# A change to a kernel

A Trainium2 kernel in Tile. Each change is traced through the code before it is run; then its result is given, and at the end why.

## The inputs

From the reference program:

~~~python
D_MODEL = 1024
BATCH = 1
SEQ = 1024
DEPTH = 1
GRID_W = 64
CTX_LEN = 256
EPS = 1e-6
RG_WIDTH = D_MODEL
RG_BLOCKS = 16
RG_BLOCK = RG_WIDTH // RG_BLOCKS
RG_C = 8.0
CONV_W = 4
CONV_PAD_LEFT = 2
ML_WIDTH = D_MODEL
ML_HEADS = 4
ML_HEAD_DIM = ML_WIDTH // ML_HEADS
ML_QKV_BLOCK = 4
ML_CHUNK = 64
N_IN = 2 * RG_WIDTH + 2 * ML_WIDTH + 2 * D_MODEL
D_FF = int(math.ceil(8 * D_MODEL / 3 / 256)) * 256
kernel_name = "hybrid_rglru_mlstm_dit_block"
~~~

The reference program's inputs, by name, type and shape:

~~~text
x: float32 [1, 1024, 1024]
c: float32 [1, 1024]
ctx: float32 [1, 256, 1024]
c_ctx: float32 [1024]
w_mod: float32 [1, 1024, 6144]
b_mod: float32 [1, 6144]
norm1_g: float32 [1, 1024]
norm2_g: float32 [1, 1024]
w_in: float32 [1, 1024, 6144]
rg_conv_w: float32 [1, 4, 1024]
rg_conv_b: float32 [1, 1024]
rg_wa: float32 [1, 2, 16, 64, 64]
rg_ba: float32 [1, 2, 1024]
rg_wx: float32 [1, 2, 16, 64, 64]
rg_bx: float32 [1, 2, 1024]
rg_lambda: float32 [1, 2, 1024]
ml_conv_w: float32 [1, 4, 1024]
ml_conv_b: float32 [1, 1024]
ml_wq: float32 [1, 256, 4, 4]
ml_wk: float32 [1, 256, 4, 4]
ml_wv: float32 [1, 256, 4, 4]
ml_wi: float32 [1, 2, 3072, 4]
ml_bi: float32 [1, 2, 4]
ml_wf: float32 [1, 2, 3072, 4]
ml_bf: float32 [1, 2, 4]
ml_norm_g: float32 [1, 1024]
ml_skip: float32 [1, 1024]
w_branch_rg: float32 [1, 1024, 1024]
w_branch_ml: float32 [1, 1024, 1024]
w_out: float32 [1, 1024, 1024]
w_ffn_in: float32 [1, 1024, 5632]
w_ffn_out: float32 [1, 2816, 1024]
final_norm_g: float32 [1024]
~~~

## The kernel

This version passes the check below. Parts that the changes do not touch are left out, as marked.

~~~python
from contextlib import ExitStack
import concourse.bass as bass
import concourse.tile as tile
from concourse import mybir
from concourse._compat import with_exitstack
F32 = mybir.dt.float32
F32R = mybir.dt.float32r
AF = mybir.ActivationFunctionType
ALU = mybir.AluOpType
PSUM = bass.MemoryType.PSUM
DRAM = bass.MemoryType.DRAM
D = 1024
T = 1024
TC = 256
KT = 8
EPS = 1e-6
NFF = 22
LP = 1284
XL = 1287
LAT = 259
NH = 4
NEG = -1e30
AHEAD = 3
EARLY = 8
KEEP = 4
MPP = 4
ENG4 = {mybir.EngineType.PE, mybir.EngineType.Activation, mybir.EngineType.DVE, mybir.EngineType.Pool}
VEC = {}
# ... lines 29 to 33 left out
NVEC = _o
@with_exitstack
def hybrid_block(ctx, tc, xT, ctxT, vec, gbias, wmod, wmt, win, wbr, wbm, wo, wfi, wfo, qkvt, wif, rgw,
                 ident_d, masks_d, sel_d, gsel_d, outT, dbg=None):
    nc = tc.nc
    def pool(name, bufs=1, space=None):
        kw = {} if space is None else {"space": space}
        if space is not DRAM:
            kw["reuse_waits"] = "tile"
        return tc.tile_pool(name=name, bufs=bufs, **kw)
    cp = ctx.enter_context(pool("const"))
    wp = ctx.enter_context(pool("wts"))
    ap = ctx.enter_context(pool("acts"))
    dp = ctx.enter_context(pool("dram", space=DRAM))
    vt = cp.tile([128, NVEC], F32, name="vt")
    nc.sync.dma_start(vt, vec)
    def V(name, i=0, n=1):
        o = VEC[name][0] + i
        return vt[:, o:o + n]
    ident = cp.tile([128, 128], F32, name="ident")
    sel = cp.tile([128, 2], F32, name="sel")
    ones = cp.tile([128, 128], F32, name="ones")
    nc.gpsimd.memset(ones, 1.0)
    modc = cp.tile([128, 48, 2], F32, name="modc")
    a1 = cp.tile([128, KT, 2], F32, name="a1")
    a2 = cp.tile([128, KT], F32, name="a2")
    g1q = cp.tile([128, KT], F32, name="g1q")
    g2h = cp.tile([128, KT], F32, name="g2h")
    s2 = cp.tile([128, KT, 32], F32, name="s2")
    sp = cp.tile([128, 16], F32, name="sp")
    nsp = cp.tile([128, 16], F32, name="nsp")
    skh = cp.tile([128, KT], F32, name="skh")
    s_xm = dp.tile([KT, 128, LP], F32, name="s_xm")
    s_G = dp.tile([128, KT, 128], F32, name="s_G")
    s_v = dp.tile([KT, 128, 10, 128], F32, name="s_v")
    s_y = dp.tile([2, KT, 128, T], F32, name="s_y")
    s_g = dp.tile([2, KT, 128, T], F32, name="s_g")
    s_xs = dp.tile([KT, 128, T], F32, name="s_xs")
    s_h = dp.tile([NFF, 128, T], F32, name="s_h")
    s_e = dp.tile([EARLY, 2, 128, 512], F32, name="s_e")
    s_s = dp.tile([1, T], F32, name="s_s")
    s_row = dp.tile([2, 2, 10, NH, 128], F32, name="s_row")
    def load_split(src, pl=None, tag="w", bufs=2, late=False):
        pl = wp if pl is None else pl
        r = wp.tile([128, KT, 128], F32, tag="wr", name="wr", bufs=3)
        nc.sync.dma_start(r, src)
        h = pl.tile([128, KT, 128], F32R, tag=tag + "h", name="wh", bufs=bufs)
        nc.gpsimd.tensor_scalar(h, r, 1.0, 0.0, op0=ALU.mult, op1=ALU.add)
        l = pl.tile([128, KT, 128], F32R, tag=tag + "l", name="wl", bufs=bufs)
        def low():
            nc.vector.tensor_tensor(l, r, h.bitcast(F32), op=ALU.subtract)
        if late:
            return h, l, low, r
        low()
        return h, l
    def gemm(w, movs, ks=range(KT), k0=0, k1=KT - 1):
        wh, wl = w[:2]
        for k in ks:
            f, e = k == k0, k == k1
            for o, h, l in movs:
                nc.tensor.matmul(o, lhsT=wh[:, k], rhs=h(k), start=f, stop=False)
            for o, h, l in movs:
                nc.tensor.matmul(o, lhsT=wh[:, k], rhs=l(k), start=False, stop=False)
            for o, h, l in movs:
                nc.tensor.matmul(o, lhsT=wl[:, k], rhs=h(k), start=False, stop=e)
    def at(h, k, sl):
        return h[k][:, sl] if isinstance(h, list) else h[:, k, sl]
    sls = [slice(0, 512), slice(512, 1024)]
    def halves(ps, h, l):
        return [(ps[:, t], (lambda k, t=t: at(h, k, sls[t])), (lambda k, t=t: at(l, k, sls[t]))) for t in range(2)]
    def act_pool():
        return (ap.tile([128, KT, T], F32R, tag="ah", name="ah"), ap.tile([128, KT, T], F32R, tag="al", name="al"))
    def rstd_cols(pool_, v, n, tag):
        P = v.shape[0]
        y = pool_.tile([P, n], F32, tag=tag + "y", name="ry")
        u = pool_.tile([P, n], F32, tag=tag + "u", name="ru")
        nc.scalar.activation(u, v, AF.Sqrt)
        nc.vector.reciprocal(y, u)
        nc.vector.tensor_tensor(u, y, y, op=ALU.mult)
        nc.vector.tensor_tensor(u, u, v, op=ALU.mult)
        nc.vector.tensor_scalar(u, u, -0.5, 1.5, op0=ALU.mult, op1=ALU.add)
        nc.vector.tensor_tensor(y, y, u, op=ALU.mult)
        return y
    def rms_cols(pool_, pc, acc, n):
        for c in range(n):
            nc.tensor.matmul(pc[:, c:c + 1], lhsT=acc[:, c * 128:(c + 1) * 128], rhs=ones[:, 0:1], start=True, stop=True)
        v = pool_.tile([128, n], F32, tag="rmsv", name="rmsv")
        nc.vector.tensor_scalar(v, pc[:, 0:n], 1.0 / D, EPS, op0=ALU.mult, op1=ALU.add)
        return rstd_cols(pool_, v, n, "rms")
    def bcast_col(pool_, y, out):
        dg = pool_.tile([128, 128], F32, tag="dg", name="dg", bufs=4)
        nc.vector.tensor_scalar(dg, ident, y, None, op0=ALU.mult)
        nc.tensor.matmul(out, lhsT=ones, rhs=dg, start=True, stop=True)
    def rms_bcast(pool_, pp, ctag, acc, n, outs):
        y = rms_cols(pool_, pp.tile([128, 512], F32, tag=ctag, name="prms"), acc, n)
        for c in range(n):
            bcast_col(pool_, y[:, c:c + 1], outs(c))
    def log1p_exp_neg(pool_, ab, tag):
        P, n = ab.shape
        d = pool_.tile([P, n], F32, tag=tag + "d", name="lpd")
        l = pool_.tile([P, n], F32, tag=tag + "l", name="lpl")
        z = pool_.tile([P, n], F32, tag=tag + "z", name="lpz")
# ... lines 136 to 146 left out
    def modulate(pool_, x_k, m, a, sh, rb, h, l, tag, n):
        tmp = pool_.tile([128, n], F32, tag=tag, name="mtmp", bufs=2)
        nc.vector.scalar_tensor_tensor(tmp, x_k, a, rb, op0=ALU.mult, op1=ALU.mult)
        nc.scalar.activation(h, tmp, AF.Identity, bias=sh)
        nc.vector.scalar_tensor_tensor(l, tmp, sh, h.bitcast(F32), op0=ALU.add, op1=ALU.subtract)
    def conv(y, X, cw, cb, m):
        nc.vector.tensor_scalar(y, X[:, 0:LP], V(cw, m), V(cb, m), op0=ALU.mult, op1=ALU.add)
        for j in range(1, 4):
            nc.vector.scalar_tensor_tensor(y, X[:, j:j + LP], V(cw, 8 * j + m), y, op0=ALU.mult, op1=ALU.add)
    def conv_pads(X):
        nc.gpsimd.memset(X[:, 0:2], 0.0)
        nc.gpsimd.memset(X[:, 258:261], 0.0)
        nc.gpsimd.memset(X[:, 1285:1287], 0.0)
    uh, ul = act_pool()
    midp = tc.tile_pool(name="mid", bufs=1)
    mid = midp.__enter__()
    cols = mid.tile([128, 3, 128], F32, name="cols")
    decs = mid.tile([128, 128], F32, name="decs")
    ucp = tc.tile_pool(name="uc", bufs=1)
    uc = ucp.__enter__()
    ch = uc.tile([128, KT, TC], F32R, name="ch")
    cl = uc.tile([128, KT, TC], F32R, name="cl")
    wfp = tc.tile_pool(name="wf", bufs=1, side="right", reuse_waits="tile")
    wf_ = wfp.__enter__()
    with ExitStack() as es:
        es0 = ExitStack()
        pg_ = es0.enter_context(pool("p0g", bufs=3, space=PSUM))
        ps_ = es0.enter_context(pool("p0s", bufs=2, space=PSUM))
        xpp = tc.tile_pool(name="xp", bufs=3, reuse_waits="tile")
        xp = xpp.__enter__()
        def new_x():
            X = xp.tile([128, XL], F32, tag="X", name="X")
            conv_pads(X)
            return X
        def put_latent(X, pg):
            Xv = X[:, 261:1285].rearrange("p (w r) -> p w r", r=16)
            for t in range(2):
                nc.scalar.activation(Xv[:, :, 8 * t:8 * t + 8], pg[:, t].rearrange("p (r w) -> p w r", r=8), AF.Copy)
        with pool("p0") as p0:
            nc.sync.dma_start(sel, sel_d)
            nc.sync.dma_start(ident, ident_d)
            t = p0.tile([128, 16], F32, name="sil")
# ... lines 189 to 194 left out
            ab = p0.tile([128, 16], F32, name="lamab")
            nc.scalar.activation(ab, lam, AF.Abs)
            log1p_exp_neg(p0, ab, "lam")
            nc.vector.tensor_scalar(sp, lam, -1.0, 0.0, op0=ALU.mult, op1=ALU.max)
            nc.vector.tensor_tensor(sp, sp, ab, op=ALU.add)
            nc.vector.tensor_scalar(sp, sp, 8.0, None, op0=ALU.mult)
            nc.vector.tensor_scalar(nsp, sp, -1.0, None, op0=ALU.mult)
            nc.vector.tensor_scalar(skh, V("skip", 0, 8), 0.5, None, op0=ALU.mult)
            x_sb, c_sb = {}, {}
            def load_mod(*idx):
                for i in idx:
                    wms[i] = p0.tile([128, KT, 128], F32, tag="wm", name="wm", bufs=4)
                    nc.sync.dma_start(wms[i], wmod[i])
            def load_x(k):
                x_sb[k] = p0.tile([128, T], F32, tag="x", name="x", bufs=5)
                nc.sync.dma_start(x_sb[k], xT[:, k])
            def load_c():
                for j in range(2):
                    t_ = p0.tile([128, KT, 128], F32, tag="wm", name="wm", bufs=4).rearrange("p (a b) c -> p a (b c)", b=2)
                    nc.sync.dma_start(t_, ctxT[:, 4 * j:4 * j + 4])
                    for k in range(4):
                        c_sb[4 * j + k] = t_[:, k]
            accl, sqx = [p0.tile([128, T], F32, name=n) for n in ("accl", "sqx")]
            accc = p0.tile([128, TC], F32, name="accc")
            rb = p0.tile([128, T], F32, name="rb")
            shw = p0.tile([128, 3], F32, name="shw")
            wms = {}
            load_mod(8, 9)
            load_x(0)
            wfirst = [load_split(win[16], wf_, "f", late=True)]
            load_mod(10, 11)
            load_x(1)
            wfirst.append(load_split(win[17], wf_, "f", late=True))
            load_x(2)
            psms = {}
            def mod_a(*idx):
                psb = ps_.tile([128, 512], F32, tag="s", name="psmod")
                for i, ix in enumerate(idx):
                    r = wms[ix]
                    for k in range(KT):
                        q = k % 4
                        nc.tensor.matmul(psb[32 * q:32 * q + 32, 128 * i:128 * i + 128], lhsT=s2[:, k], rhs=r[:, k],
                                         start=k < 4, stop=k >= 4, tile_position=(0, 32 * q))
                mo = p0.tile([128, 512], F32, tag="mo", name="mo", bufs=2)
                nc.scalar.activation(mo[:, 0:128 * len(idx)], psb[:, 0:128 * len(idx)], AF.Copy)
                psms[idx] = mo
            def mod_b(*idx):
                mo, n, i0 = psms[idx], len(idx), idx[0]
                psm = ps_.tile([128, 512], F32, tag="s", name="psm")
                for i in range(n):
                    nc.tensor.matmul(psm[:, 2 * i:2 * i + 2], lhsT=mo[:, 128 * i:128 * i + 128], rhs=sel, start=True, stop=True)
                nc.vector.tensor_tensor(modc[:, i0:i0 + n], psm[:, 0:2 * n].rearrange("p (k c) -> p k c", c=2),
                                        V("b_mod", i0, n).unsqueeze(2).to_broadcast([128, n, 2]), op=ALU.add)
                if i0 >= 8:
                    k = i0 - 8
                    nc.vector.scalar_tensor_tensor(a1[:, k:k + n], modc[:, i0:i0 + n], 1.0,
                                                   V("n1g", k, n).unsqueeze(2).to_broadcast([128, n, 2]), op0=ALU.add, op1=ALU.mult)
            def ctx_sums():
                for k in range(KT):
                    if k == 0:
                        nc.scalar.activation(accc, c_sb[0], AF.Square)
                    else:
                        sq = p0.tile([128, TC], F32, tag="sqc", name="sqc", bufs=2)
                        nc.scalar.activation(sq, c_sb[k], AF.Square)
                        nc.gpsimd.tensor_tensor(accc, accc, sq, op=ALU.add)
            KB = (4, 5, 6, 7, 3, 0, 1, 2)
            def part(k, *ms):
                for m in ms:
                    gemm(wfirst[m], halves(pgs[m], uh, ul), [k], *((0, 7), (0, 7), (3, 2), (KB[0], KB[-1]))[m])
            def un_h(k):
                nc.scalar.activation(uh[:, k], x_sb[k], AF.Copy, scale=a1[:, k, 0:1])
            def un_lo(k):
                nc.vector.scalar_tensor_tensor(ul[:, k], x_sb[k], a1[:, k, 0:1], uh[:, k].bitcast(F32), op0=ALU.mult, op1=ALU.subtract)
            def un_sq(k):
                sq = accl if k == 0 else (rb, sqx)[k % 2]
                nc.scalar.activation(sq, x_sb[k], AF.Square)
                if k:
                    nc.vector.tensor_tensor(accl, accl, sq, op=ALU.add)
            def normed(k):
                nc.vector.scalar_tensor_tensor(x_sb[k], x_sb[k], a1[:, k, 0:1], rb, op0=ALU.mult, op1=ALU.mult)
                nc.scalar.activation(uh[:, k], x_sb[k], AF.Identity, bias=modc[:, k, 0:1])
            def normed_low(k):
                h, l = uh[:, k].bitcast(F32), ul[:, k]
                nc.vector.scalar_tensor_tensor(l, x_sb[k], modc[:, k, 0:1], h, op0=ALU.add, op1=ALU.subtract)
            with tc.manual_schedule(engines=ENG4):
                pgs = [pg_.tile([128, 2, 512], F32, tag="g", name="pg") for _ in range(3)]
# ... lines 281 to 283 left out
                load_x(3)
                wfirst.append(load_split(win[18], late=True))
                load_x(4)
                un_h(0)
                wfirst[0][2]()
                un_lo(0)
                mod_a(10, 11)
                load_mod(14, 15)
                un_h(1)
                un_lo(1)
                wfirst[1][2]()
                un_sq(0)
                load_x(5)
                mod_b(10, 11)
                part(0, 0, 1)
                un_h(2)
                un_lo(2)
                un_sq(1)
                load_x(6)
                part(1, 0, 1)
                mod_a(12, 13)
                un_h(3)
                un_lo(3)
                wfirst[2][2]()
                un_sq(2)
                load_x(7)
                part(2, 0, 1)
                mod_b(12, 13)
                load_mod(4, 5, 6, 7)
                un_h(4)
                un_lo(4)
                part(3, 0, 1)
                mod_a(14, 15)
                un_sq(3)
# ... lines 318 to 320 left out
                un_sq(4)
                part(3, 2)
                part(4, 0, 1)
                un_h(6)
                un_lo(6)
                un_sq(5)
                load_mod(0, 1, 2, 3)
                part(4, 2)
                un_h(7)
                un_lo(7)
                un_sq(6)
                un_sq(7)
                part(5, 0, 1)
                yr = rms_cols(p0, ps_.tile([128, 512], F32, tag="s", name="prms"), accl, 8)
                part(5, 2)
                mod_a(4, 5, 6, 7)
                part(6, 0)
                rbl = []
                for j in range(2):
                    rbl.append(ps_.tile([128, 512], F32, tag="s", name="rbl"))
                    for c in range(4):
                        bcast_col(p0, yr[:, 4 * j + c:4 * j + c + 1], rbl[j][:, c * 128:c * 128 + 128])
                    nc.scalar.activation(rb[:, sls[j]], rbl[j], AF.Copy)
                part(6, 1, 2)
                mod_b(4, 5, 6, 7)
                part(7, 0, 1, 2)
                normed(4)
                normed(5)
                normed_low(4)
                load_x(0)
                mod_a(0, 1, 2, 3)
                load_c()
                part(0, 2)
                mod_b(0, 1, 2, 3)
                xs = [new_x() for _ in range(3)]
                normed(6)
                normed_low(5)
                load_x(1)
                put_latent(xs[0], pgs[0])
                part(1, 2)
                normed(7)
                normed_low(6)
                load_x(2)
                put_latent(xs[1], pgs[1])
                psh = ps_.tile([128, 512], F32, tag="s", name="psh")
                def psh_mm(m):
                    for kk in range(KT):
                        nc.tensor.matmul(psh[:, m:m + 1], lhsT=wfirst[m][3][:, kk], rhs=modc[:, kk, 0:1], start=kk == 0, stop=kk == KT - 1)
                psh_mm(0)
                part(2, 2)
                wfirst.append(load_split(win[19], late=True))
                normed(3)
                normed_low(7)
                put_latent(xs[2], pgs[2])
                wfirst[3][2]()
                es0.close()
                pg_ = es.enter_context(pool("p1g", bufs=2, space=PSUM))
                ps_ = es.enter_context(pool("p1s", bufs=3, space=PSUM))
                pc_ = es.enter_context(pool("p1p", bufs=1, space=PSUM))
                pgs.append(pg_.tile([128, 2, 512], F32, tag="g", name="pg"))
                ctx_sums()
                for i, k in enumerate(KB):
                    if 5 <= i + 2 < KT:
                        normed(KB[i + 2])
                    if 4 <= i + 1 < KT:
                        normed_low(KB[i + 1])
                    part(k, 3)
                    if i < 2:
                        psh_mm(i + 1)
                    if i == 2:
                        nc.vector.tensor_copy(shw, psh[:, 0:3])
                    if i == 3:
                        yc = rms_cols(p0, pc_.tile([128, 512], F32, tag="c", name="prms"), accc, 2)
                    if i == 5:
                        rbc = ps_.tile([128, 512], F32, tag="s", name="rbc")
                        for c in range(2):
                            bcast_col(p0, yc[:, c:c + 1], rbc[:, c * 128:c * 128 + 128])
                    if i in (0, 2, 4):
                        m = i // 2
                        X = xs[m]
                        xv = X[:, 261:1285].rearrange("p (w r) -> p w r", r=16)
                        nc.gpsimd.tensor_tensor(xv, xv, rb.rearrange("p (r w) -> p w r", r=16), op=ALU.mult)
                    if i in (3, 5, 7):
                        m = (i - 3) // 2
                        X = xs[m]
                        nc.scalar.activation(X[:, 261:1285], X[:, 261:1285], AF.Identity, bias=shw[:, m:m + 1])
                for k in range(KT):
                    nc.vector.scalar_tensor_tensor(c_sb[k], c_sb[k], a1[:, k, 1:2], rbc[:, 0:TC], op0=ALU.mult, op1=ALU.mult)
                    nc.scalar.activation(ch[:, k], c_sb[k], AF.Identity, bias=modc[:, k, 1:2])
                for k in range(KT):
                    nc.vector.scalar_tensor_tensor(cl[:, k], c_sb[k], modc[:, k, 1:2], ch[:, k].bitcast(F32), op0=ALU.add, op1=ALU.subtract)
            pgs = pgs[3:]
        with pool("p1") as p1:
            qvp = tc.tile_pool(name="qv", bufs=1, side="right", reuse_waits="tile")
            qv = qvp.__enter__()
            qk = qv.tile([128, 3, KT, 128], F32, name="qk")
            wi = qv.tile([128, 3, KT, 32], F32, name="wi")
            G = qv.tile([128, KT, 128], F32, name="G")
            wv = p1.tile([128, KT, 128], F32, name="wv")
            M = p1.tile([128, KT, 2, 32], F32, name="M")
            gacc = p1.tile([128, LP], F32, name="gacc")
            gs = p1.tile([128, 16], F32, name="gsel")
            gb = p1.tile([128, 2], F32, name="gb")
# ... lines 424 to 429 left out
            def small_mats():
                nc.vector.tensor_scalar(wi[:, 1], wi[:, 1], 1.0 / 16.0, None, op0=ALU.mult)
                for m in range(KT):
                    ps = ps_.tile([128, 512], F32, tag="s", name="psG")
                    nc.tensor.matmul(ps[:, 0:128], lhsT=qk[:, 0, m], rhs=qk[:, 1, m], start=True, stop=True)
                    nc.tensor.matmul(ps[:, 128:160], lhsT=qk[:, 0, m], rhs=wi[:, 0, m], start=True, stop=False)
                    nc.tensor.matmul(ps[:, 128:160], lhsT=qk[:, 1, m], rhs=wi[:, 1, m], start=False, stop=True)
                    nc.tensor.matmul(ps[:, 160:192], lhsT=qk[:, 2, m], rhs=wi[:, 2, m], start=True, stop=True)
                    nc.vector.tensor_copy(G[:, m], ps[:, 0:128])
                    nc.vector.tensor_scalar(M[:, m, 0], ps[:, 128:160], 0.5, None, op0=ALU.mult)
                    nc.vector.tensor_copy(M[:, m, 1], ps[:, 160:192])
            pcs = []
            def latent(m):
                wfirst.append(load_split(win[16 + m]))
                pgs.append(pg_.tile([128, 2, 512], F32, tag="g", name="pg"))
                gemm(wfirst[m], halves(pgs[-1], uh, ul))
            def context(m):
                pcs.append(pc_.tile([128, 512], F32, tag="c", name="pc"))
                gemm(wfirst[m], [(pcs[-1][:, 0:TC], lambda k: ch[:, k], lambda k: cl[:, k])])
            small_mats()
            nc.gpsimd.dma_start(s_G, G)
            qvp.__exit__(None, None, None)
            context(0)
            for m in range(KT):
                if m < 3:
                    X = xs[m]
                else:
                    X = new_x()
                    put_latent(X, pgs.pop(0))
                nc.scalar.activation(X[:, 2:258], pcs.pop(0)[:, 0:TC], AF.Copy)
                if m == 1:
                    wfp.__exit__(None, None, None)
# ... lines 462 to 465 left out
                y = p1.tile([128, LP], F32, tag="cy", name="cy", bufs=1)
                conv(y, X, "mlcw", "mlcb", m)
                xm = p1.tile([128, LP], F32, tag="xm", name="xm", bufs=3)
# ... lines 469 to 471 left out
                vs = p1.tile([128, 10, 128], F32, tag="vs", name="vs", bufs=2)
                for c0 in (0, 4, 8):
                    n = min(4, 10 - c0)
                    pv = ps_.tile([128, 512], F32, tag="s", name="pv")
                    for c in range(c0, c0 + n):
                        o = 2 + c * 128 if c < 2 else 261 + (c - 2) * 128
                        nc.tensor.matmul(pv[:, (c - c0) * 128:(c - c0 + 1) * 128], lhsT=X[:, o:o + 128], rhs=wv[:, m],
                                         start=True, stop=True)
                    nc.scalar.activation(vs[:, c0:c0 + n], pv[:, 0:n * 128], AF.Copy)
                nc.gpsimd.dma_start(s_v[m], vs)
                if m % 2 == 0:
                    prev = (X, xm)
                else:
                    for a, b in ((0, 512), (512, 1024), (1024, LP)):
                        ps = ps_.tile([128, 512], F32, tag="s", name="pgt")
                        srcs = ((m - 1, 0, prev[1], 0), (m - 1, 1, prev[0], 2), (m, 0, xm, 0), (m, 1, X, 2))
                        for q, (mm, j, s, o) in enumerate(srcs):
                            nc.tensor.matmul(ps[32 * q:32 * q + 32, 0:b - a], lhsT=M[:, mm, j], rhs=s[:, a + o:b + o],
                                             start=True, stop=True, tile_position=(0, 32 * q))
                        if m == 1:
                            nc.vector.tensor_copy(gacc[:, a:b], ps[:, 0:b - a])
                        else:
                            nc.vector.tensor_tensor(gacc[:, a:b], gacc[:, a:b], ps[:, 0:b - a], op=ALU.add)
            def tok(c):
                return c * 128 + (0 if c < 2 else LAT - 256)
            rwp = tc.tile_pool(name="rows", bufs=1, side="right", reuse_waits="tile")
            rw_ = rwp.__enter__()
            def rt(nm, n=128):
                return rw_.tile([128, n], F32, name=nm)
            pgr = ps_.tile([128, 512], F32, tag="s", name="pgr")
            for c in range(10):
                nc.tensor.matmul(pgr[:, 16 * c:16 * c + 16], lhsT=gacc[:, tok(c):tok(c) + 128], rhs=gs, start=True, stop=True)
            gcol = rw_.tile([128, 2, 2, 64], F32, name="gcol")
            nc.gpsimd.memset(gcol, 0.0)
# ... lines 506 to 508 left out
            pr = ps_.tile([128, 512], F32, tag="s", name="prow")
            LI, LF, ab = rt("LI"), rt("LF"), rt("ab")
            for j, dst in ((0, LI), (1, LF)):
                nc.tensor.transpose(pr[:, 128 * j:128 * j + 128], gcol[:, j].rearrange("p d x -> p (d x)"), ident)
                nc.scalar.activation(dst, pr[:, 128 * j:128 * j + 128], AF.Identity, bias=gb[:, j:j + 1])
            nc.vector.scalar_tensor_tensor(ab, LF, -1.0, LF, op0=ALU.mult, op1=ALU.max)
            log1p_exp_neg(rw_, ab, "lf")
# ... lines 516 to 525 left out
            pe = ps_.tile([128, 512], F32, tag="s", name="pend")
            er = rw_.tile([1, 4, 128], F32, name="er")
# ... lines 528 to 531 left out
            for h in range(NH):
                for o, st, i0 in ((slice(h, 40, 4), None, 0.0), (slice(68 + h, 63, -4), None, 0.0),
                                  (slice(100 + h, 71, -4), 64 + h, None)):
                    init = i0 if st is None else er[:, 2, st:st + 1]
                    nc.vector.tensor_tensor_scan(er[:, 2, o], er[:, 0, o], er[:, 1, o], init, op0=ALU.add, op1=ALU.max)
            for o, i0, n in ((4, 0, 36), (64, 68, 4), (100, 64, 4), (72, 76, 28)):
# ... lines 538 to 544 left out
            for p_, o in ((lo, 127), (hi, 0)):
                nc.vector.tensor_copy(ae[p_], A[p_, o:o + 1])
            nc.scalar.activation(si, A, AF.Exp, bias=mp)
            nc.scalar.activation(ws, LI, AF.Exp, bias=ae)
            nc.scalar.activation(mm, mm, AF.Exp, scale=-1.0)
            nc.scalar.activation(ae, ae, AF.Exp, bias=mp)
            for d in range(2):
                for j, t in enumerate((A, si)):
                    nc.sync.dma_start(s_row[j, d].rearrange("c h t -> (c h) t"), t[64 * d:64 * d + 40])
            dg = rt("dgd")
            nc.vector.tensor_scalar(dg, ident, ae, None, op0=ALU.mult)
            pk = ps_.tile([128, 512], F32, tag="s", name="pcol")
            for j, t in enumerate((LI, ws, mm)):
                nc.tensor.transpose(pk[:, 128 * j:128 * j + 128], t, ident)
            nc.tensor.matmul(pk[:, 384:512], lhsT=ones, rhs=dg, start=True, stop=True)
            nc.vector.tensor_copy(cols, pk[:, 0:384].rearrange("p (a b) -> p a b", a=3))
            nc.vector.tensor_copy(decs, pk[:, 384:512])
# ... lines 562 to 565 left out
    def side_gemm(mi):
        w = load_split(win[mi])
        pg = pg_.tile([128, 2, 512], F32, tag="g", name="pg")
        gemm(w, halves(pg, uh, ul))
        return pg
    def side_tanh(pg, t):
        nc.scalar.activation(t, pg.rearrange("p a b -> p (a b)"), AF.Tanh, scale=0.5)
        return t
    def side_store(j, m, pg, t):
        nc.gpsimd.dma_start(s_g[j, m], side_tanh(pg, t))
    sides = [(j, m) for j in range(2) for m in range(KT)]
    with pool("p2") as p2, pool("p2c", bufs=1, space=PSUM) as pc_:
        def rg_in(m):
            w = load_split(win[m])
            pg = pg_.tile([128, 2, 512], F32, tag="g", name="pg")
            pc = pc_.tile([128, 512], F32, tag="c", name="pc")
            gemm(w, halves(pg, uh, ul) + [(pc[:, 0:TC], lambda k: ch[:, k], lambda k: cl[:, k])])
            X = p2.tile([128, XL], F32, tag="X", name="X", bufs=3)
            conv_pads(X)
            nc.scalar.activation(X[:, 2:258], pc[:, 0:TC], AF.Copy)
            nc.scalar.activation(X[:, 261:1285], pg.rearrange("p a b -> p (a b)"), AF.Copy)
            xc = p2.tile([128, LP], F32, tag="xc", name="xc", bufs=2)
            conv(xc, X, "rgcw", "rgcb", m)
            return xc
        def rg_xsplit(xc):
            xh = p2.tile([128, LP], F32R, tag="xh", name="xh", bufs=2)
            xl = p2.tile([128, LP], F32R, tag="X", name="xl", bufs=3)
            nc.scalar.activation(xh, xc, AF.Identity)
            nc.vector.tensor_tensor(xl, xc, xh.bitcast(F32), op=ALU.subtract)
            return xh, xl
        def rg_weights(m):
            rw = wp.tile([128, KT, 128], F32, tag="wr", name="rw", bufs=3)[:, 0:4]
            nc.sync.dma_start(rw, rgw[:, m])
            rh = p2.tile([128, 4, 128], F32R, tag="rh", name="rh", bufs=1)
            rl = p2.tile([128, 4, 128], F32R, tag="rl", name="rl", bufs=1)
            nc.gpsimd.tensor_scalar(rh, rw, 1.0, 0.0, op0=ALU.mult, op1=ALU.add)
            nc.vector.tensor_tensor(rl, rw, rh.bitcast(F32), op=ALU.subtract)
            return rh, rl
        def rg_gates(m, xc, xh, xl, rh, rl):
            rr, ii = [], []
            for d in range(2):
                for j, (bn, dst) in enumerate((("ba", rr), ("bx", ii))):
                    pt = pc_.tile([128, 1536], F32, tag="gt", name="pt")
                    for a, b in ((0, 512), (512, 1024), (1024, LP)):
                        q = 2 * d + j
                        nc.tensor.matmul(pt[:, a:b], lhsT=rh[:, q], rhs=xh[:, a:b], start=True, stop=False)
                        nc.tensor.matmul(pt[:, a:b], lhsT=rh[:, q], rhs=xl[:, a:b], start=False, stop=False)
                        nc.tensor.matmul(pt[:, a:b], lhsT=rl[:, q], rhs=xh[:, a:b], start=False, stop=True)
                    g = p2.tile([128, LP], F32, tag=f"g{j}", name="g", bufs=2)
                    nc.scalar.activation(g, pt[:, 0:LP], AF.Sigmoid, bias=V(bn, 8 * d + m))
                    dst.append(g)
                nc.gpsimd.tensor_tensor(ii[d], ii[d], xc, op=ALU.mult)
            return rr, ii
        def rg_gelu_gemm(m):
            w = load_split(win[8 + m])
            pg = pg_.tile([128, 2, 512], F32, tag="g", name="pg")
            gemm(w, halves(pg, uh, ul))
            return pg
        def rg_gelu_in(m, pg):
            pgf = pg.rearrange("p a b -> p (a b)")
            gs = p2.tile([128, T], F32, tag="gs", name="gs", bufs=1)
            gx = p2.tile([128, T], F32, tag="gx", name="gx", bufs=1)
            nc.scalar.activation(gx, pgf, AF.Copy)
            nc.scalar.activation(gs, gx, AF.Square)
            nc.gpsimd.tensor_scalar(gs, gs, 0.044715, 1.0, op0=ALU.mult, op1=ALU.add)
            nc.gpsimd.tensor_tensor(gs, gs, gx, op=ALU.mult)
            return gs, gx
        def rg_out(m, rr, ii, gs, gx):
            av = []
            for d in range(2):
                a = p2.tile([128, LP], F32, tag="a", name="a", bufs=2)
                nc.scalar.activation(a, rr[d], AF.Exp, scale=nsp[:, 8 * d + m:8 * d + m + 1])
                nc.scalar.activation(rr[d], rr[d], AF.Tanh, scale=sp[:, 8 * d + m:8 * d + m + 1])
                a2_ = p2.tile([128, LP], F32, tag="a2", name="a2_", bufs=1)
# ... lines 640 to 645 left out
            for d in range(2):
# ... lines 647 to 649 left out
                if d == 0:
                    c_, l_, i_ = slice(0, 256), slice(LAT, LAT + T), slice(255, 256)
                else:
                    c_, l_, i_ = slice(255, None, -1), slice(e, LAT - 1, -1), slice(0, 1)
                nc.vector.tensor_tensor_scan(b[:, c_], a[:, c_], b[:, c_], 0.0, op0=ALU.mult, op1=ALU.add)
# ... lines 655 to 659 left out
        with tc.manual_schedule(engines={mybir.EngineType.Activation}):
            xc = rg_in(0)
            xs_ = rg_xsplit(xc)
            for m in range(KT):
                rw_ = rg_weights(m)
                nxc = rg_in(m + 1) if m < KT - 1 else None
                last = m == KT - 1
                gp = rg_gelu_gemm(m) if last else None
                if last:
                    sj, sm = sides.pop(0)
                    sg = side_gemm(32 + 8 * sj + sm)
                gates = rg_gates(m, xc, *xs_, *rw_)
                if last:
                    side_store(sj, sm, sg, p2.tile([128, LP], F32, tag="xc", name="st", bufs=2)[:, 0:T])
# ... lines 674 to 679 left out
    sidep = tc.tile_pool(name="side", bufs=1, side="right", reuse_waits="tile")
    sp_ = sidep.__enter__()
    def gate_out(n):
        for _ in range(n):
            j, m = sides.pop(0)
            side_store(j, m, side_gemm(32 + 8 * j + m), sp_.tile([128, T], F32, tag="t4", name="t4", bufs=3))
    with pool("p3") as p3, pool("p3s", bufs=4, space=PSUM) as ps_:
        masks = p3.tile([128, 2, 128], F32, name="masks")
        G = p3.tile([128, KT, 128], F32, name="G")
        nc.sync.dma_start(masks, masks_d)
        nc.sync.dma_start(G, s_G)
        def head(h, tm):
            xa = []
            for k in range(2):
                xk = p3.tile([128, LP], F32, tag="xa", name="xa", bufs=2)
                nc.sync.dma_start(xk, s_xm[2 * h + k])
                xa.append(xk)
            vv = p3.tile([128, 10, 257], F32, tag="vv", name="vv", bufs=1)
# ... lines 698 to 700 left out
            SW = p3.tile([128, 2, 8, 128], F32, tag="SW", name="SW", bufs=1)
            Sb = p3.tile([128, 2, 8, 128], F32, tag="Sb", name="Sb", bufs=1)
# ... lines 703 to 705 left out
            def col(j, c, d):
                o = 64 * d + 4 * c + h
                return cols[:, j, o:o + 1]
            q = p3.tile([128, 2, T], F32, tag="q", name="q", bufs=1)
            for k in range(2):
                pq = pg_.tile([128, 2, 512], F32, tag="g", name="pq")
# ... lines 712 to 715 left out
            for c0 in (0, 4):
                pS = ps_.tile([128, 4, 128], F32, tag="s", name="pS")
# ... lines 718 to 727 left out
            hb = p3.tile([128, 8, 256], F32, tag="hb", name="hb", bufs=1)
            mv = p3.tile([128, 8, 2], F32, tag="mv", name="mv", bufs=2)
            C = [None, None]
            kt = p3.tile([128, 10, 256], F32, tag="kt", name="kt", bufs=1)
            def keys(c):
                pT = ps_.tile([128, 512], F32, tag="s", name="pT")
                for k in range(2):
                    nc.tensor.transpose(pT[:, 128 * k:128 * k + 128], xa[k][:, tok(c):tok(c) + 128], ident)
                nc.scalar.activation(kt[:, c], pT[:, 0:256], AF.Copy)
            def wkeys(d, c):
                xw = p3.tile([128, 256], F32, tag="xw", name="xw", bufs=4)
                nc.gpsimd.tensor_scalar(xw, kt[:, c], col(1, c, d), None, op0=ALU.mult)
                return xw
            def wq(d, c):
                qs = p3.tile([128, 2, 128], F32, tag="qs", name="qs", bufs=4)
                nc.gpsimd.tensor_tensor(qs, q[:, :, (c - 2) * 128:(c - 1) * 128],
                                        Sb[:, d:d + 1, c - 2].to_broadcast([128, 2, 128]), op=ALU.mult)
                return qs
            def prep(d, c, last):
                return (wq(d, c) if c >= 2 else None), (None if last else wkeys(d, c))
            def step(d, c, pre):
                qs, xw = pre
                if c >= 2:
                    l = c - 2
                    po = ps_.tile([128, 512], F32, tag="s", name="po")
# ... lines 753 to 755 left out
                if xw is not None:
                    Cn = p3.tile([128, 2, 257], F32, tag=f"C{d}", name="Cn", bufs=2)
                    for k in range(2):
                        pC = ps_.tile([128, 512], F32, tag="s", name="pC")
# ... lines 760 to 767 left out
                if c >= 2:
                    r = p3.tile([128, 1], F32, tag="r", name="r", bufs=4)
                    den = p3.tile([128, 1], F32, tag="den", name="den", bufs=4)
# ... lines 771 to 776 left out
                    else:
                        nc.vector.scalar_tensor_tensor(hb[:, l], po[:, 0:256], r, hb[:, l], op0=ALU.mult, op1=ALU.add)
                        st = p3.tile([128, 6], F32, tag="st", name="st", bufs=2)
# ... lines 780 to 785 left out
            def ahead(i):
                if i < len(todo):
                    d, c, last = todo[i]
                    if not last and c not in done:
                        done.add(c)
                        keys(c)
                    pre[i] = prep(d, c, last)
# ... lines 793 to 797 left out
            v = p3.tile([128, 8], F32, tag="lnv", name="lnv")
# ... lines 799 to 802 left out
            for k in range(2):
                m = 2 * h + k
                y = p3.tile([128, T], F32, tag="y", name="y", bufs=1)
                for c0 in (0, 4):
                    pT = ps_.tile([128, 512], F32, tag="s", name="pT2")
# ... lines 808 to 818 left out
        for h in range(NH):
            tm = [side_tanh(side_gemm(24 + 2 * h + k), sp_.tile([128, T], F32, tag="t4", name="t4", bufs=3)) for k in range(2)]
# ... lines 821 to 825 left out
    if True:
        def mix_tiles():
            return ([mp_.tile([128, T], F32R, tag=f"yh{k}", name="yh") for k in range(KT)],
                    [mp_.tile([128, T], F32R, tag=f"yl{k}", name="yl") for k in range(KT)])
        def reload(h, l, src):
            nc.sync.dma_start(l.bitcast(F32), src)
            nc.scalar.activation(h, l.bitcast(F32), AF.Identity)
            nc.vector.tensor_tensor(l, l.bitcast(F32), h.bitcast(F32), op=ALU.subtract)
# ... lines 834 to 843 left out
        finp = tc.tile_pool(name="fin", bufs=1, side="right", reuse_waits="tile")
# ... lines 845 to 847 left out
        xs = fin.tile([128, KT, T], F32, name="xs")
# ... lines 849 to 851 left out
        srow = mp_.tile([128, T], F32, name="srow")
        nc.sync.dma_start(srow, s_s.to_broadcast([128, T]))
        def mod_late(n):
            i0 = mods[0]
            for _ in range(n):
                i = mods.pop(0)
                r = wp.tile([128, KT, 128], F32, tag="wr", name="wr", bufs=3).rearrange("p a b -> p (a b)")
                nc.sync.dma_start(r, wmt[i - 16])
                nc.vector.tensor_tensor_reduce(r, r, srow, 1.0, 0.0, op0=ALU.mult, op1=ALU.add, accum_out=modc[:, i, 0:1])
            nc.vector.tensor_tensor(modc[:, i0:i0 + n, 0], modc[:, i0:i0 + n, 0], V("b_mod", i0, n), op=ALU.add)
        mh, ml = None, None
        nw = load_split(wbr[0])
        for pass_ in range(2 * KT):
# ... lines 865 to 867 left out
            pg = pg_.tile([128, 2, 512], F32, tag="g", name="pg")
# ... lines 869 to 875 left out
            else:
# ... lines 877 to 879 left out
                tg = mp_.tile([128, T], F32, tag="tg", name="tg", bufs=1)
# ... lines 881 to 895 left out
        def area(t, o):
            return lambda k: t[:, 2 * o + k // 2, sls[k % 2]]
# ... lines 898 to 900 left out
        def out_proj(m, t, acc):
            sl = sls[t]
            w = load_split(wo[m])
            po = pg_.tile([128, 2, 512], F32, tag="g", name="po")
# ... lines 905 to 909 left out
            else:
                sq = fin.tile([128, 512], F32, tag="sq", name="sq", bufs=1)
                nc.scalar.activation(sq, xs[:, m, sl], AF.Square)
                nc.vector.tensor_tensor(acc, acc, sq, op=ALU.add)
        def scaled(m, t, rb):
            z = xs[:, m, sls[t]]
            nc.vector.scalar_tensor_tensor(z, z, a2[:, m:m + 1], rb, op0=ALU.mult, op1=ALU.mult)
            return z
        def shifted(z, m, h, l):
            sh = modc[:, 24 + m, 0:1]
            nc.scalar.activation(h, z, AF.Identity, bias=sh)
            nc.vector.scalar_tensor_tensor(l, z, sh, h.bitcast(F32), op0=ALU.add, op1=ALU.subtract)
        accs = [fin.tile([128, 512], F32, tag="acc", name="acc", bufs=2) for _ in range(2)]
        for m in range(KT):
            out_proj(m, 0, accs[0])
        for m in range(KT + 2):
            if m < KT:
                out_proj(m, 1, accs[1])
            if m == 0:
                y = rms_cols(fin, pg_.tile([128, 2, 512], F32, tag="g", name="prms")[:, 0], accs[0], 4)
            elif m == 1:
                pr = pg_.tile([128, 2, 512], F32, tag="g", name="pr")[:, 0]
# ... lines 932 to 938 left out
        dsh = fin.tile([128, 4], F32, name="dsh")
# ... lines 940 to 944 left out
    for n in ("T2", "T3", "T4"):
        hl_ = [ts.tile([128, 4, 512], F32R, tag=n + x, name="t" + x) for x in "hl"]
        opB[n] = tuple((lambda k, t_=t_: t_[:, k]) for t_ in hl_)
    pq = ctx.enter_context(pool("ffg", bufs=8, space=PSUM))
    def bank(tag="p", bufs=8):
        return pq.tile([128, 512], F32, tag=tag, name="p" + tag, bufs=bufs)
    def prod(w, B):
        (wh, wl), (bh, bl) = w, B
        o = bank()
        n = 4
        for k in range(n):
            nc.tensor.matmul(o, lhsT=wh(k), rhs=bh(k), start=k == 0, stop=False)
            nc.tensor.matmul(o, lhsT=wh(k), rhs=bl(k), start=False, stop=False)
            nc.tensor.matmul(o, lhsT=wl(k), rhs=bh(k), start=False, stop=k == n - 1)
        return o
    def half(w, j):
        return tuple((lambda k, x=x: x[:, 4 * j + k]) for x in w)
    def tile_c():
        return cr.tile([128, 512], F32, tag="c", name="c", bufs=12)
    def add(o, v, p):
        nc.vector.tensor_tensor(o, v, p, op=ALU.add)
        return o
    class Quad:
        def __init__(self, src0, src1):
            self.src = src0, src1
            self.r0 = self.raw(src0)
            self.early = False
            h = wp.tile([128, KT, 128], F32R, tag="wh", name="wh", bufs=2)
            nc.gpsimd.tensor_scalar(h, self.r0, 1.0, 0.0, op0=ALU.mult, op1=ALU.add)
            l = wp.tile([128, KT, 128], F32R, tag="wl", name="wl", bufs=2)
            nc.vector.tensor_tensor(l, self.r0, h.bitcast(F32), op=ALU.subtract)
            self.w0 = h, l
        def raw(self, src):
            r = wp.tile([128, KT, 128], F32, tag="wr", name="wr", bufs=3)
            nc.sync.dma_start(r, src)
            return r
        def combos(self):
# ... lines 982 to 984 left out
            def parts(v):
                h = ff.tile([128, 4, 128], F32R, tag="oh", name="oh", bufs=6)
                l = ff.tile([128, 4, 128], F32R, tag="ol", name="ol", bufs=6)
                nc.gpsimd.tensor_scalar(h, v, 1.0, 0.0, op0=ALU.mult, op1=ALU.add)
                nc.vector.tensor_tensor(l, v, h.bitcast(F32), op=ALU.subtract)
                return tuple((lambda k, x=x: x[:, k]) for x in (h, l))
            def comb(a, b, op):
                v = ff.tile([128, 4, 128], F32, tag="os", name="os", bufs=3)
                nc.vector.tensor_tensor(v, a, b, op=op)
                return v
# ... lines 995 to 1001 left out
        def first(self, kept=None):
            ps = [prod(half(self.w0, i), opB[n]) for i, n in ((0, "B11"), (1, "B21"))]
            self.uv = [tile_c() for _ in range(2)]
            for i in range(2):
                nc.scalar.activation(self.uv[i], ps[i], AF.Copy)
                if kept is not None:
                    nc.sync.dma_start(kept[i], self.uv[i])
            self.kept = kept
# ... lines 1010 to 1024 left out
    NP = NFF // 2
    crp = pool("cs")
    cr = crp.__enter__()
    def quad(n):
        j, kind = n // 2, n % 2
        return Quad(wfi[j + kind * NFF], wfi[j + NP + kind * NFF])
# ... lines 1031 to 1058 left out
    def gated(j, kind, q, gs):
        if kind == 0:
            for p in q:
                t = ff.tile([128, 512], F32, tag="th", name="th", bufs=2)
                nc.scalar.activation(t, p, AF.Tanh, scale=0.5)
                nc.vector.scalar_tensor_tensor(p, t, 1.0, p, op0=ALU.add, op1=ALU.mult)
            return q
        for i, p in enumerate(q):
            nc.vector.tensor_tensor(p, gs[i], p, op=ALU.mult)
            f, t = ((j, 0), (j + NP, 1), (j + NP, 0), (j, 1))[i]
            nc.gpsimd.dma_start(s_h[f, :, sls[t]], p)
# ... lines 1070 to 1072 left out
    def hidden(f, pl, tag, bufs):
        i = order.index(f) % KT
        if i // 4 not in hhl:
            hhl[i // 4] = ap.tile([128, KT, T], F32R, tag=("ah", "al")[i // 4], name="hh")
        hh, hl = (hhl[i // 4][:, i % 4 + o] for o in (0, 4))
        g = pl.tile([128, KT, 128], F32, tag=tag, name="g", bufs=bufs).rearrange("p a b -> p (a b)")
        nc.sync.dma_start(g, s_h[f])
        nc.scalar.activation(hh, g, AF.Identity)
        nc.vector.tensor_tensor(hl, g, hh.bitcast(F32), op=ALU.subtract)
        return hh, hl
# ... lines 1083 to 1095 left out
    fin = ctx.enter_context(tc.tile_pool(name="res", bufs=1, side="right", reuse_waits="tile"))
    xs = fin.tile([128, KT, T], F32, name="xs")
    with pool("ffo") as fp:
        warm = fp.tile([128, 1], F32, name="warm")
# ... lines 1100 to 1102 left out
        def out_part(po, m, sl, ws, hs):
            n = len(hs)
            for i in range(n):
                (wh, wl), (hh, hl) = ws[i], hs[i]
                nc.tensor.matmul(po, lhsT=wh[:, m], rhs=hh[:, sl], start=i == 0, stop=False)
                nc.tensor.matmul(po, lhsT=wh[:, m], rhs=hl[:, sl], start=False, stop=False)
                nc.tensor.matmul(po, lhsT=wl[:, m], rhs=hh[:, sl], start=False, stop=i == n - 1)
        def group(fs):
            return [hidden(f, fp, "fg", 3) for f in fs], [load_split(wfo[f], fp, "o", 6) for f in fs]
# ... lines 1112 to 1122 left out
        def last_out(sl, hooks, last=False):
            n = sl.stop - sl.start
            acc = fp.tile([128, 512], F32, tag="acc", name="acc", bufs=3)
            for m in range(KT):
# ... lines 1127 to 1132 left out
                else:
                    sq = fp.tile([128, 512], F32, tag="sq", name="sq", bufs=2)[:, 0:n]
# ... lines 1135 to 1141 left out
        class Norm:
            def __init__(self, sl, acc, last=False):
                self.sl, self.acc, self.last, self.n = sl, acc, last, sl.stop - sl.start
            def cols(self):
                self.y = rms_cols(fp, bank(), self.acc, self.n // 128)
            def out(self):
# ... lines 1148 to 1151 left out
                if not self.last:
                    rs = fp.tile([128, 512], F32, tag="rs", name="rs", bufs=2)
# ... lines 1154 to 1168 left out
    def __init__(self, t):
        self.t = t
    def tile(self, *a, **k):
        return self.t
_INS = ["xT", "ctxT", "vec", "gbias", "wmod", "wmt", "win", "wbr", "wbm", "wo", "wfi", "wfo", "qkvt", "wif", "rgw",
        "ident", "masks", "sel", "gsel"]
def layout(inputs):
    import numpy as np
    f = {k: np.asarray(v) for k, v in inputs.items()}
    def chan(v):
        v = v.reshape(-1, 128)
        return v.T
    def tiles(w):
        K, N = w.shape
        return np.ascontiguousarray(w.reshape(K // 128, 128, N // 128, 128).transpose(2, 1, 0, 3))
    def toks(x):
        return np.ascontiguousarray(x[0].T.reshape(KT, 128, -1).transpose(1, 0, 2))
# ... lines 1186 to 1232 left out
        "win": tiles(f["w_in"][0]), "wbr": tiles(f["w_branch_rg"][0]), "wbm": tiles(f["w_branch_ml"][0]),
# ... lines 1234 to 1238 left out
def kernel(**inputs):
# ... lines 1240 to 1247 left out
    for name in _INS:
        a = _np.ascontiguousarray(lay[name])
        arrays[f"in_{name}"] = a
        args.append(nc.dram_tensor(f"in_{name}", a.shape, _mybir.dt.from_np(a.dtype), kind="ExternalInput").ap())
    args.append(nc.dram_tensor("out_0", (128, KT, T), F32, kind="ExternalOutput").ap())
# ... lines 1253 to 1258 left out
~~~

## The check

Each version is built for the chip and then run in the instruction-level simulator with its race detector on. The run must end, and the outputs must be finite and agree with the reference within bounds. A version can fail by a data race, a semaphore race, a deadlock, NaN or inf, wrong values, a read of memory that it has not written, or a refusal by the build. The simulator fills memory that was never written with NaN and refuses most reads of bytes that still belong to an earlier tile. Tile gives a tile its slot at its first write; tiles of one tag take their slots in the order in which the code first writes them, while other ready work may be reordered; a deadlock over slots is found when the kernel is built.

## Change 1, to the kernel above

~~~diff
--- before.py
+++ after.py
@@ -362,53 +362,51 @@
                 normed_low(6)
                 load_x(2)
                 put_latent(xs[1], pgs[1])
-                psh = ps_.tile([128, 512], F32, tag="s", name="psh")
-                def psh_mm(m):
-                    for kk in range(KT):
-                        nc.tensor.matmul(psh[:, m:m + 1], lhsT=wfirst[m][3][:, kk], rhs=modc[:, kk, 0:1], start=kk == 0, stop=kk == KT - 1)
-                psh_mm(0)
                 part(2, 2)
                 wfirst.append(load_split(win[19], late=True))
                 normed(3)
                 normed_low(7)
                 put_latent(xs[2], pgs[2])
                 wfirst[3][2]()
+                normed(0)
+                normed_low(3)
+                ctx_sums()
+                normed(1)
+                normed_low(0)
                 es0.close()
                 pg_ = es.enter_context(pool("p1g", bufs=2, space=PSUM))
                 ps_ = es.enter_context(pool("p1s", bufs=3, space=PSUM))
                 pc_ = es.enter_context(pool("p1p", bufs=1, space=PSUM))
                 pgs.append(pg_.tile([128, 2, 512], F32, tag="g", name="pg"))
-                ctx_sums()
+                psh = ps_.tile([128, 512], F32, tag="s", name="psh")
+                pshl = [(m, kk) for m in range(3) for kk in range(KT)]
                 for i, k in enumerate(KB):
-                    if 5 <= i + 2 < KT:
-                        normed(KB[i + 2])
-                    if 4 <= i + 1 < KT:
-                        normed_low(KB[i + 1])
-                    part(k, 3)
-                    if i < 2:
-                        psh_mm(i + 1)
+                    for w, u in ((0, uh), (0, ul), (1, uh)):
+                        for t in range(2):
+                            nc.tensor.matmul(pgs[3][:, t], lhsT=wfirst[3][w][:, k], rhs=u[:, k, sls[t]], start=i == 0 and w == 0 and u is uh,
+                                             stop=i == 7 and w == 1)
+                        if pshl:
+                            m, kk = pshl.pop(0)
+                            nc.tensor.matmul(psh[:, m:m + 1], lhsT=wfirst[m][3][:, kk], rhs=modc[:, kk, 0:1], start=kk == 0, stop=kk == KT - 1)
+                    if i == 1:
+                        yc = rms_cols(p0, pc_.tile([128, 512], F32, tag="c", name="prms"), accc, 2)
+                        normed(2)
+                        normed_low(1)
+                        rbc = ps_.tile([128, 512], F32, tag="s", name="rbc")
                     if i == 2:
-                        nc.vector.tensor_copy(shw, psh[:, 0:3])
-                    if i == 3:
-                        yc = rms_cols(p0, pc_.tile([128, 512], F32, tag="c", name="prms"), accc, 2)
-                    if i == 5:
-                        rbc = ps_.tile([128, 512], F32, tag="s", name="rbc")
                         for c in range(2):
                             bcast_col(p0, yc[:, c:c + 1], rbc[:, c * 128:c * 128 + 128])
-                    if i in (0, 2, 4):
-                        m = i // 2
-                        X = xs[m]
-                        xv = X[:, 261:1285].rearrange("p (w r) -> p w r", r=16)
-                        nc.gpsimd.tensor_tensor(xv, xv, rb.rearrange("p (r w) -> p w r", r=16), op=ALU.mult)
-                    if i in (3, 5, 7):
-                        m = (i - 3) // 2
-                        X = xs[m]
-                        nc.scalar.activation(X[:, 261:1285], X[:, 261:1285], AF.Identity, bias=shw[:, m:m + 1])
-                for k in range(KT):
-                    nc.vector.scalar_tensor_tensor(c_sb[k], c_sb[k], a1[:, k, 1:2], rbc[:, 0:TC], op0=ALU.mult, op1=ALU.mult)
-                    nc.scalar.activation(ch[:, k], c_sb[k], AF.Identity, bias=modc[:, k, 1:2])
+                        normed_low(2)
+                        for kk in range(KT):
+                            nc.vector.scalar_tensor_tensor(c_sb[kk], c_sb[kk], a1[:, kk, 1:2], rbc[:, 0:TC], op0=ALU.mult, op1=ALU.mult)
+                            nc.scalar.activation(ch[:, kk], c_sb[kk], AF.Identity, bias=modc[:, kk, 1:2])
+                nc.vector.tensor_copy(shw, psh[:, 0:3])
                 for k in range(KT):
                     nc.vector.scalar_tensor_tensor(cl[:, k], c_sb[k], modc[:, k, 1:2], ch[:, k].bitcast(F32), op0=ALU.add, op1=ALU.subtract)
+                for m, X in enumerate(xs):
+                    xv = X[:, 261:1285].rearrange("p (w r) -> p w r", r=16)
+                    nc.gpsimd.tensor_tensor(xv, xv, rb.rearrange("p (r w) -> p w r", r=16), op=ALU.mult)
+                    nc.scalar.activation(X[:, 261:1285], X[:, 261:1285], AF.Identity, bias=shw[:, m:m + 1])
             pgs = pgs[3:]
         with pool("p1") as p1:
             qvp = tc.tile_pool(name="qv", bufs=1, side="right", reuse_waits="tile")
~~~

### Trace

1. Hunks, in order.
 - `psh` and `psh_mm` leave the old `ps_` (p0s, 2 bufs); `psh_mm(0)` before `part(2, 2)` goes.
 - After `wfirst[3][2]()`: `normed(0)`, `normed_low(3)`, `ctx_sums()`, `normed(1)`, `normed_low(0)` come ahead of `es0.close()`.
 - `psh` is taken from the new `ps_` (p1s, tag "s", 3 bufs), and `pshl` lists 24 (m, kk) pairs.
 - `part(k, 3)` becomes inline matmuls into `pgs[3]` with one psh matmul after each.
 - `rms_cols` of `accc` moves to i == 1 with `normed(2)`, `normed_low(1)`; the `rbc` broadcast, `normed_low(2)` and the `c_sb`/`ch` loop move to i == 2.
 - The `shw` copy comes after the loop; the X multiply and bias follow the `cl` loop.

2. Shapes and indices of the inline gemm. For each k, the pairs (0, uh), (0, ul), (1, uh) over t = 0, 1 give 6 matmuls, the three products of `gemm`. Each t half is [128, 512] fp32, one bank. `start` is true at i = 0, w = 0, u = uh for both halves; `stop` at i = 7, w = 1. Order over k is KB = 4,5,6,7,3,0,1,2, eight trips. The sum matches the old one.

3. psh counts. One pop follows every gemm matmul, 6 per trip: i = 0 issues (0,0)..(0,5); i = 1 issues (0,6), (0,7), (1,0)..(1,3); i = 2 and i = 3 take the remaining 12. All 24 finish at i = 3, before `nc.vector.tensor_copy(shw, psh[:, 0:3])`. The three groups share one bank but run one after another, so a later `start` that clears the bank's bits finds the earlier group complete. `pgs[3]` sits in two other banks. No accumulation fault here.

4. PSUM space. Old: p0g 3 × 2 banks + p0s 2 = 8. New: p1g 2 × 2 + p1s 3 + p1p 1 = 8. In the loop p1s holds `psh` and `rbc`, 2 of 3; p1p holds `prms`. It fits.

5. Moved normalisations. Is each `uh[:, k]`, `ul[:, k]` written before its read? The order is `normed(3)`, `normed_low(7)`, `normed(0)`, `normed_low(3)`, `normed(1)`, `normed_low(0)` before the loop, `normed(2)` and `normed_low(1)` at i = 1, `normed_low(2)` at i = 2. Slices 0, 1, 2 are read at i = 5, 6, 7. Each `normed_low(k)` follows its `normed(k)`. `part(0..2, 2)`, which read the un-normalised slices, are traced before `normed(0..2)`. Closed by that order.

6. The psh operand: `lhsT=wfirst[m][3][:, kk]`. Element 3 of the late tuple is `r`, from `r = wp.tile([128, KT, 128], F32, tag="wr", name="wr", bufs=3)`. Three loads use this tag in this block before the diff's region: `load_split(win[16], ...)`, `load_split(win[17], ...)`, `load_split(win[18], late=True)`. A fourth is `wfirst.append(load_split(win[19], late=True))`. Four tiles, three slots: when does one come free?

7. Before the change. Readers of the win[16] tile: the Pool conversion to `h`, the DVE `low`, and `psh_mm(0)`. All were issued before the win[19] load, so that tile was released and its slot went to win[19]. The tiles of win[17] and win[18] were held until `psh_mm(1)`, `psh_mm(2)` in trips 0 and 1, which was harmless: two slots held, one free.

8. After the change. The last readers of all three tiles are psh matmuls inside the loop: win[16] until (0,7) at i = 1, win[17] until (1,7) at i = 2, win[18] until (2,7) at i = 3. So when the DMA for win[19] first writes its `r`, no slot is free, whichever slot is picked. A release depends on every accessor of the tile, so the earliest possible slot is win[16]'s, after psh matmul (0,7) on TensorE.

9. Can TensorE reach (0,7)? Trip i = 0 begins with `nc.tensor.matmul(pgs[3][:, t], lhsT=wfirst[3][w][:, k], ...)`, w = 0, k = 4, t = 0. Its stationary operand is `h` of win[19], written by `nc.gpsimd.tensor_scalar(h, r, 1.0, 0.0, ...)` from the very `r` waiting for the slot. This matmul precedes (0,0) in the code, and 8 gemm matmuls precede (0,7). The chain is: win[19] DMA → needs release of win[16]'s `r` → needs psh (0,7) → behind the first `pgs[3]` matmul on TensorE → needs `h` of win[19] → needs win[19] DMA. A cycle.

10. Could the scheduler pull psh matmuls ahead of the gemm? The code is inside `with tc.manual_schedule(engines=ENG4)`, and ENG4 contains PE, Activation, DVE and Pool, so the written order holds on those engines. The Trainium skill also states that TensorE's matmuls start and complete in program order; its reorder window only pulls weight loads ahead. Nothing lets (0,7) pass.

11. A second loop through DVE. `wfirst[3][2]()`, the subtraction `l = r - h` for win[19], is written before `normed(0)`, so DVE stops there too, and the later `normed`, `normed_low` wait behind it. Pool stops at the win[19] conversion ahead of the `ctx_sums` adds. `psh` itself need not be involved; the wr tag alone closes the cycle.

12. Could a stale read come first instead, with win[19] overwriting win[16]'s bytes? That would need the slot to be handed over before the tile's last reader. The release waits for all accessors, psh included, so the load is withheld and no overwritten bytes are read. Could hidden lines change the slot count? The printed `bufs=3` fixes it, and further "wr" tiles could only add holders; the three `r` tiles are kept live by the printed psh reads alone.

13. Remaining places. `ch` reads `c_sb[kk]` after its scaling; `cl` reads `c_sb` and `ch` afterwards; `rbc` is filled before the `c_sb` loop. The X multiply is on Pool with SBUF operands, and the bias on ScalarE follows the `shw` copy. `yc` is made at i = 1 from `accc` finished by `ctx_sums()`. None adds a fault.

14. Ranking. The only fault found is the slot cycle on tag "wr": the removal of `psh_mm(0)` from before the win[19] load removed the release it relied on. It depends on no timing, so it should appear on every schedule, as a deadlock over slots at build, before any value is computed.

Verdict before the run: it deadlocks (chance of passing: 3 in 100).

### Result

The version deadlocked.

~~~text
DeadlockException: Deadlock detected!
Tile X_1184 (needed by I-1185, InstMemset from kernel.py::157) is waiting for a slot of tag 'X' (without tag= or offset=, a tile's tag is its name) of pool 'xp' (bufs=3); all of that tag's slots are held by X_621, X_625, X_629.
Tile wr_659 (needed by I-660, InstDMACopy from kernel.py::79) is waiting for a slot of tag 'wr' (without tag= or offset=, a tile's tag is its name) of pool 'wts' (bufs=3); all of that tag's slots are held by wr_157, wr_168, wr_210.
If the tiles on a line above must be live at the same time, raise bufs= for their tag or give some of them another tag.
  line 1251, in kernel: with _tile.TileContext(nc) as tc:
~~~

## Trying a fix

Step 9 found it: wr_659 is the `r` of win[19], and wr_157, wr_168, wr_210 are those of win[16] to win[18]. X_1184 waits behind that cycle. The repair must put one tile's last psh reads ahead of the first `pgs[3]` matmul.

~~~diff
--- before.py
+++ after.py
@@ -380,5 +380,7 @@
                 pgs.append(pg_.tile([128, 2, 512], F32, tag="g", name="pg"))
                 psh = ps_.tile([128, 512], F32, tag="s", name="psh")
-                pshl = [(m, kk) for m in range(3) for kk in range(KT)]
+                for kk in range(KT):
+                    nc.tensor.matmul(psh[:, 0:1], lhsT=wfirst[0][3][:, kk], rhs=modc[:, kk, 0:1], start=kk == 0, stop=kk == KT - 1)
+                pshl = [(m, kk) for m in range(1, 3) for kk in range(KT)]
                 for i, k in enumerate(KB):
                     for w, u in ((0, uh), (0, ul), (1, uh)):
~~~

The eight matmuls for m = 0 need only win[16], `modc` and a bank freed by work written before `wfirst[3][2]()`, so win[16]'s slot comes free without win[19]. The other 16 pairs run as 6, 6 and 4, ending at i = 2. Space is unchanged. The remaining risk is a second fault hidden behind the deadlock, in the left-out loads or the moved normalisations; none is visible in the printed lines. Chance of passing: 85 in 100.

The patched version passed the check.

The pass confirms the "wr" cycle and, with tag "X" untouched, that `X_1184` only waited behind it. The patch cures the fault by removing the cycle; it was not run on a chip. It gives up the interleaving of eight of the 24 psh matmuls. "The repair must put one tile's last psh reads ahead" is too strong: one more slot for the four tiles would break the cycle too. "The other 16 pairs run as 6, 6 and 4, ending at i = 2" is false: `if pshl:` stands under `for w, u`, so they run three a trip in trips 0 to 4 and one in the next, ending at i = 5.

## Why change 1 failed

The deciding rule comes from Tile's release per tile: a slot returns only after the tile's last accessor, here a psh read. In the kernel before the change, `psh_mm(0)` stood before `load_split(win[19], late=True)`, so win[16]'s last read waited for nothing that win[19] supplies, and its slot came free.

On a chip. The build stops while the instructions are being ordered, so no program exists and nothing reaches a chip.

The trace in hindsight. Steps 6 to 9 decided it: four tiles, three slots, and the earliest release behind the first matmul that needs the fourth tile.

Steps 1, 3, 8 and 9 miscount the psh matmuls. `if pshl:` stands under `for w, u`, not under `for t`, so one pair is popped after every two gemm matmuls, three a trip. (0,7), the eighth pair, falls at i = 2, after 16 gemm matmuls; (1,7), the sixteenth, at i = 5; (2,7), the twenty-fourth, at i = 7. The `shw` copy still follows all of them, and (0,7) still stands behind the first `pgs[3]` matmul, so the cycle is the same.

The last sentence of step 11 is false. The psh reads are what hold the three slots; without them win[16]'s tile would be released before the loop and there would be no cycle.

The failing run agrees with step 10 on the order on TensorE and with step 12 that the load is withheld. The patched version passed with the moved normalisations left in place, which bears out steps 5 and 13 for the check. The trace did not foresee the message's line on tag `X`.

To carry over. When a change moves the last read of a tile later under a fixed engine order, count the live tiles of its tag against `bufs` at the next load of that tag, and check whether the moved read now stands behind work that needs that load.
